# A change to a kernel

A Trainium2 kernel in Tile for eight cores. Each change is traced through the code before it is run; then its result is given, and at the end why.

## The inputs

From the reference program:

~~~python
D_MODEL = 1024
BATCH = 1
SEQ = 1024
DEPTH = 2
N_META = 16
BLOCK = 128
WINDOW = 128
A_HEADS = 8
A_KV_HEADS = 2
A_HEAD_DIM = 64
A_WIDTH = A_HEADS * A_HEAD_DIM
B_HEADS = 8
B_NOPE_DIM = 64
B_ROPE_DIM = 32
B_V_DIM = 64
B_WIDTH = B_HEADS * B_V_DIM
Q_LORA_RANK = 256
KV_LORA_RANK = 128
MIX_WIDTH = A_WIDTH + B_WIDTH
IN_SIZES = (A_WIDTH, A_KV_HEADS * A_HEAD_DIM, A_KV_HEADS * A_HEAD_DIM, A_WIDTH,
            Q_LORA_RANK, KV_LORA_RANK, B_ROPE_DIM, B_WIDTH)
IN_WIDTH = 2 * A_WIDTH + 2 * A_KV_HEADS * A_HEAD_DIM + Q_LORA_RANK + KV_LORA_RANK + B_ROPE_DIM + B_WIDTH
N_BUCKETS = 32
MAX_DISTANCE = 128
ROPE_THETA = 10000.0
EPS = 1e-6
kernel_name = "hymba_swa_mla_hybrid_encoder"
_drawn_inputs = setup_float32
def setup_float32(seed: int = 0) -> dict:
    key = jax.random.key(0)
    ks = jax.random.split(key, 16)
    f32 = jnp.float32
    nrm = lambda k, s, sc: jax.random.normal(k, s, f32) * sc
    gain = lambda k, s: 1.0 + 0.1 * jax.random.normal(k, s, f32)
    return {
        "x": nrm(ks[0], (BATCH, SEQ, D_MODEL), 1.0),
        "meta_tokens": nrm(ks[1], (N_META, D_MODEL), 1.0),
        "rel_bias_table": nrm(ks[2], (N_BUCKETS, A_HEADS), 0.5),
        "norm_in": gain(ks[3], (DEPTH, D_MODEL)),
        "w_in": nrm(ks[4], (DEPTH, D_MODEL, IN_WIDTH), D_MODEL ** -0.5),
        "sink_a": nrm(ks[5], (DEPTH, A_HEADS), 0.5),
        "norm_q_lat": gain(ks[6], (DEPTH, Q_LORA_RANK)),
        "w_uq": nrm(ks[7], (DEPTH, Q_LORA_RANK, B_HEADS * (B_NOPE_DIM + B_ROPE_DIM)), Q_LORA_RANK ** -0.5),
        "norm_kv_lat": gain(ks[8], (DEPTH, KV_LORA_RANK)),
        "w_ukv": nrm(ks[9], (DEPTH, KV_LORA_RANK, B_HEADS * (B_NOPE_DIM + B_V_DIM)), KV_LORA_RANK ** -0.5),
        "norm_out_a": gain(ks[10], (DEPTH, A_WIDTH)),
        "norm_out_b": gain(ks[11], (DEPTH, B_WIDTH)),
        "w_out": nrm(ks[12], (DEPTH, MIX_WIDTH, D_MODEL), MIX_WIDTH ** -0.5),
        "norm_final": gain(ks[13], (D_MODEL,)),
    }
def setup_float32(seed=0):
    import zlib
    import numpy as np
    out = dict(_drawn_inputs(seed))
    spreads = {}
    factors = {'sink_a': 8.0}
    for name, (base, spread) in spreads.items():
        noise = np.random.default_rng([zlib.crc32(name.encode()), seed]).standard_normal(out[name].shape)
        drawn = base * np.exp(spread * noise) if base else spread * noise
        out[name] = __import__('jax').numpy.asarray(drawn.astype(out[name].dtype))
    for name, factor in factors.items():
        out[name] = (out[name] * factor).astype(out[name].dtype)
    return out
def setup_inputs():
    return {k: jnp.asarray(v).astype(jnp.bfloat16) for k, v in setup_float32(0).items()}
~~~

## The kernel

This version passes the check below. Parts that the changes do not touch are left out, as marked.

~~~python
import numpy as np
import ml_dtypes
import concourse.bass as bass
from concourse import mybir
from concourse.replica_groups import dma_engine_bitmask_d2d, dma_engine_bitmask_pcie, get_cc_xor_peer_info
BF = mybir.dt.bfloat16
F32 = mybir.dt.float32
I32 = mybir.dt.int32
ET = mybir.EngineType
AF = mybir.ActivationFunctionType
OP = mybir.AluOpType
AX = mybir.AxisListType
# ... lines 13 to 18 left out
NVEC = SEG3 + 256
# ... lines 20 to 64 left out
def _to_rank0(arm, rank):
    to = get_cc_xor_peer_info(arm.logical - arm.logical % 8 + rank, rank, node_id_4=arm.node_id_4)
# ... lines 67 to 70 left out
class Op:
    def __init__(self, ways, deps, new, use, at, tail):
        self.ways, self.deps, self.new, self.use, self.at, self.tail = ways, list(deps), new, use, at, tail
        self.end = None
class Order:
# ... lines 76 to 79 left out
    def op(self, eng, dur, fn, deps=(), new=None, use=(), at=0, tail=0, alt=None):
        o = Op([(eng, dur, fn)] + ([alt] if alt else []), deps, new, use, at, tail)
        self.ops.append(o)
        for k in tuple(use) + ((new[0],) if new else ()):
            self.users.setdefault(k, []).append(o)
        return o
    def emit(self, o, way, end=0.0):
        if o.new:
            self.tiles[o.new[0]] = self.alloc(o.new[1])
            self.queue[o.new[1]].append(o.new[0])
        way[2]()
        o.eng, o.end = way[0], end
    def now(self, *ops):
        for o in ops:
            self.emit(o, o.ways[0])
    @staticmethod
    def lat(a, b):
        if b == "IF":
            return 700
        if a == "NET":
            return 550
        if b == "NET":
            return 350
        return 200 if a == "PE" and b != "PE" else 0 if a == b else 130
    def run(self):
        todo = [o for o in self.ops if o.end is None]
        prio = {}
        after = {}
        for o in self.ops:
            for d in o.deps:
# ... lines 110 to 116 stand in the diff
        free = {"PE": 0, "ACT": 0, "DVE": 0, "POOL": 0, "NET": 0, "SP": 0, "IF": 0}
        mm = 0
        while todo:
            best = []
            for o in todo:
                if any(d.end is None for d in o.deps):
                    continue
                prev = []
                if o.new:
                    q = self.queue[o.new[1]]
                    nb = self.BUFS[o.new[1]]
                    if len(q) >= nb:
                        prev = self.users[q[-nb]]
                        if any(u.end is None for u in prev):
                            continue
                for w in o.ways:
                    t = max([free[w[0]], o.at] + [d.end + self.lat(d.eng, w[0]) for d in list(o.deps) + prev])
                    best.append((t, t + w[1], o, w))
            if not best:
                num = {id(o): i for i, o in enumerate(self.ops)}
                print("STUCK", {t: [(k, [u.end for u in self.users[k]]) for k in q[-4:]] for t, q in self.queue.items()}, free)
                for o in todo[:400]:
                    nm = [k for k, v in self.users.items() if o in v]
                    print(num[id(o)], o.ways[0][0], nm, [ (num[id(d)], [k for k, v in self.users.items() if d in v], d.ways[0][0]) for d in o.deps if d.end is None])
            first = min(b[0] for b in best)
            t, end, o, w = max((b for b in best if b[0] <= first + 60), key=lambda b: (prio[b[2]], -b[1]))
# ... lines 143 to 147 left out
            if w[0] != "IF" and pe > free["PE"] + 350 and t >= free["PE"] + 300 and all(u.end is not None and u.end < free["PE"] for u in slots):
# ... lines 149 to 151 left out
                self.emit(d, d.ways[0], free["PE"] + 265)
# ... lines 153 to 161 left out
def kernel(tc, ins, outs):
# ... lines 163 to 165 left out
    with ExitStack() as ctx:
# ... lines 167 to 173 left out
        drp = ctx.enter_context(tc.tile_pool(name="drp", bufs=1, space=bass.MemoryType.DRAM))
# ... lines 175 to 229 left out
        def after(insts, other):
# ... lines 231 to 296 left out
        lim = cst.tile([1, 1], F32, name="lim")
        nc.gpsimd.memset(lim[:], 55.0 ** 2)
        nc.gpsimd.memset(VA[:, 0:8, 64:128], 1.0)
        nc.gpsimd.memset(VA[:, 8, :], 0.0)
        nc.gpsimd.memset(VA[0:16, 8, 64:128], 1.0)
        gall = cst.tile([128, 22], F32, name="gall")
        gam = cst.tile([128, 2, 8], BF, name="gam")
        def small_weights():
            g2 = PS("pa")
            nc.tensor.matmul(g2[:, 0:22], lhsT=gr2[:], rhs=ident[0:22, 0:22], start=True, stop=True)
            nc.scalar.copy(gall[:], g2[:, 0:22])
            for l in range(2):
                wuq[l] = cst.tile([128, 2, 128], BF, name=f"wuq{l}")
                wukv[l] = cst.tile([128, 128], BF, name=f"wukv{l}")
            scale_weights(0)
        def scale_weights(l):
            gq_ = gall[:, 0:4].rearrange("p (l k) -> p l k", l=2)
            nc.gpsimd.tensor_scalar_mul(wukv[l][:], wukv_raw[:, l], gall[:, 4 + l:5 + l])
            for k in range(2):
# ... lines 316 to 323 stand in the diff
        bias = cst.tile([128, 8, 402], BF, name="bias")
        biasm = cst.tile([8, 2, 146], BF, name="biasm")
        def bias_tables(vec_d, vec):
            d = [nc.sync.dma_start(out=vec_d[:], in_=vec[:])]
            vt = vec_d[:, :].tensor
            def toep(off, np_, width):
                return bass.AP(vt, off, [[1, np_], [NVEC, 8], [1, width]])
            off_meta = (SEG2 - 143) - ((pid_s >= 1) + (pid_s >= 2)) * 128
            d.append(nc.sync.dma_start(out=bias[:, :, 16:400], in_=toep(SEG2, 128, 384)))
            d.append(nc.sync.dma_start(out=bias[:, :, 0:16], in_=toep(off_meta, 128, 16)))
            for hh in range(4):
                off = (SEG2 + 254 + hh * NVEC) - pid_s * 2
                d.append(nc.sync.dma_start(out=biasm[hh * 2:hh * 2 + 2, :, 0:144], in_=bass.AP(vt, off, [[1, 2], [4 * NVEC, 2], [1, 144]])))
            return d[1:]
        def rsq(out_ap, in_ap, scale, tmp, eps=EPS):
            nc.scalar.activation(tmp, in_ap, AF.Ln, bias=eps, scale=scale)
            nc.scalar.activation(out_ap, tmp, AF.Exp, scale=-0.5)
        grp = ((0, 3), (3, 6), (6, 8))
        def front(sch, l, u, sq, us, sqs, get, at=(0, 0, 0)):
# ... lines 343 to 349 left out
            def blocks(key, tag, js, lhs, rhs, deps):
                ops = []
                for g, (k0, k1) in enumerate(grp):
# ... lines 353 to 357 left out
                    ops.append(op("PE", 67 * len(js) * (k1 - k0), fn, deps=(deps[g] if isinstance(deps[g], list) else [deps[g]]) + ops[-1:], new=(key, tag) if g == 0 else None,
                                  use=() if g == 0 else (key,), at=at[g]))
# ... lines 360 to 362 left out
            pR = blocks(f"fR{l}", "pa", (0,), lambda k, j: wA[l][:, k, 320:448], u, [[get["swap"], pM[0]]] * 3)
# ... lines 364 to 367 left out
            e1 = op("DVE", 200, lambda: nc.vector.tensor_scalar(ee[:], psM()[:, 0:130], EPS / 1024, EPS * EPS, op0=OP.mult, op1=OP.add),
# ... lines 369 to 378 left out
            def root(v, key, n):
                a = op("DVE", 204, lambda: nc.vector.scalar_tensor_tensor(v[:], tile[key][:, 0:130], 1.0 / 256, ee[:], op0=OP.mult, op1=OP.add),
# ... lines 381 to 384 left out
            k1 = op("DVE", 204, lambda: nc.vector.tensor_tensor(csr[64:128], ropek[64:128], r[64:128], op=OP.mult), deps=[r2])
            k2 = op("DVE", 204, lambda: nc.vector.tensor_tensor(krt[64:128], tile[f"fR{l}"][64:128, 0:130], csr[64:128], op=OP.mult),
                    deps=[k1, pR], use=(f"fR{l}",))
            k3 = op("DVE", 204, lambda: nc.vector.tensor_tensor(kr[64:96], krt[64:96], krt[96:128], op=OP.add), deps=[k2])
            k4 = op("DVE", 204, lambda: nc.vector.tensor_tensor(kr[96:128], krt[64:96], krt[96:128], op=OP.add), deps=[k2])
            mK = op("DVE", 204, lambda: nc.vector.tensor_tensor(mine[:, 2], psC()[:, 260:390], vK[:], op=OP.mult), deps=[xK], use=(f"fC{l}",))
            def mq():
                st["sent"] = nc.vector.tensor_tensor(mine[:, 0:2], psC()[:, 0:260].rearrange("p (a t) -> p a t", t=130),
                                                     vQ[:].unsqueeze(1).broadcast_to([128, 2, 130]), op=OP.mult)
            mQ = op("DVE", 340, mq, deps=[xQ], use=(f"fC{l}",))
            def send(name, key, dst, src):
                def fn():
                    b = get["b"]
                    sem = dict(zip(("s1", "s2", "s3", "s4", "s5"), b["cc"].sems))[name]
                    st[name] = st.get(name, 0) + b["cc"].remote_dma_broadcast_einops(dst(b), src, remote_sem=sem, repeat="R p f -> S p R f")
                return fn
            bK = op("POOL", 60, send("s1", "GK", lambda b: b["GK"][:], mine[:, 2]), deps=[mK, get["open"]], tail=9000)
            bR = op("POOL", 60, send("s1", "KA", lambda b: b["KA"][64:128], kr[64:128, :]), deps=[bK, k3, k4], tail=9000)
            bQ = op("POOL", 60, send("s5", "GQ", lambda b: b["GQ"][:], mine[:, 0:2].rearrange("p a t -> p (a t)")), deps=[bR, mQ], tail=6000)
            pK = blocks(f"fK{l}", "ps", (0, 1), lambda k, j: wB[l][:, k, j * 128:(j + 1) * 128], u, [pC, pC, pC])
            m2 = op("DVE", 340, lambda: nc.vector.tensor_tensor(mine2[:], tile[f"fK{l}"][:, 0:260].rearrange("p (a t) -> p a t", t=130),
                                                                r[:].unsqueeze(1).broadcast_to([128, 2, 130]), op=OP.mult), deps=[pK, r2], use=(f"fK{l}",))
            bV = op("POOL", 60, send("s2", "KV", lambda b: KV[:, 1:9], mine2[:].rearrange("p a t -> p (a t)")), deps=[bQ, m2], tail=3000)
# ... lines 408 to 410 left out
        def layer(l, last, sch, st, get):
            T = 128 if last else 130
            op, tile = sch.op, sch.tiles
            b = get["b"]
# ... lines 415 to 425 left out
            for g0 in (0, 2):
                pj = []
                for j in range(2):
                    def qa(g0=g0, j=j):
                        for k in range(8):
                            nc.tensor.matmul(tile[f"qa{g0}"][:, j * T:(j + 1) * T],
                                             lhsT=wC[l][:, k, (g0 + j) * 128:(g0 + j + 1) * 128],
                                             rhs=u[:, k, 0:T], start=(k == 0), stop=(k == 7))
                    pj.append(op("PE", 536, qa, deps=pj[-1:] + (st["us"] if not last else []), new=(f"qa{g0}", "pa") if j == 0 else None,
                                 use=() if j == 0 else (f"qa{g0}",), at=0 if last else 7900))
                dv = []
                for par in range(2):
                    pr = slice(par * 64, par * 64 + 64)
                    dv.append(op("DVE", 340, lambda g0=g0, par=par, pr=pr: get.update(qa=nc.vector.tensor_tensor(
                        QA[g0 * 32:g0 * 32 + 64, g0 * 2:g0 * 2 + 4].rearrange("p (j e) t -> p j e t", e=2)[:, :, par, 0:T],
                        tile[f"qa{g0}"][pr, 0:2 * T].rearrange("p (a t) -> p a t", t=T),
                        r8[pr, 0:T].unsqueeze(1).broadcast_to([64, 2, T]), op=OP.mult)), deps=pj + ([] if last else [st["r8o"]]), use=(f"qa{g0}",)))
                qas[g0 // 2] = dv
            masks = []
            if not last:
                get["wload"] = [get["tbl"](qas[0][0:1])]
                for i, c0 in enumerate((16, 272)):
                    masks.append(op("DVE", 700, lambda i=i, c0=c0: nc.vector.tensor_scalar_add(
                        bias[:, :, c0:c0 + 128], bias[:, :, c0:c0 + 128], edge[:, i:i + 1]), deps=get["wload"], at=get["at_bias"]))
            YG = w1.tile([128, 8, T], BF, name="YG", tag="YG")
            ysq = w1.tile([128, 8, T], BF, name="ysq", tag="ysq")
            ry = w1.tile([128, 2, T], F32, name="ry", tag="ry")
            tmy = w1.tile([128, 2, T], F32, name="tmy", tag="tmy")
            z = w1.tile([128, 8, T], BF, name="z", tag="z")
            ez = w1.tile([128, 8, T], F32, name="ez", tag="ez")
            gate = w1.tile([128, 8, T], BF, name="gate", tag="gate")
            def gates(part, at):
                w0 = part * 4
                zs, mms = [], []
                for g0, n in ((w0, 3), (w0 + 3, 1)):
                    key = f"gate{g0}"
                    def mm(j, key=key, g0=g0):
                        c = (g0 + j) % 4 * 128
                        for k in range(8):
                            nc.tensor.matmul(tile[key][:, j * T:(j + 1) * T], lhsT=(wE if part else wD)[l][:, k, c:c + 128], rhs=u[:, k, 0:T],
                                             start=(k == 0), stop=(k == 7))
                    ms = []
                    for j in range(n):
                        ms.append(op("PE", 540, lambda j=j, mm=mm: mm(j), deps=ms[:1] + (st["us"] if not last else []) + get.get("wload", []), new=(key, "pa") if j == 0 else None,
                                     use=() if j == 0 else (key,), at=at))
                    mms += ms
                    zs.append(op("DVE", 160 + 105 * n, lambda key=key, g0=g0, n=n: nc.vector.tensor_tensor(
                        z[:, g0:g0 + n, :], tile[key][:, 0:n * T].rearrange("p (a t) -> p a t", t=T),
                        r[:, 0:T].unsqueeze(1).broadcast_to([128, n, T]), op=OP.mult), deps=ms, use=(key,)))
# ... lines 475 to 481 stand in the diff
                gm_ = op("DVE", 340, lambda: nc.vector.tensor_tensor(gate[:, c], gate[:, c], z[:, c], op=OP.mult), deps=[e3, zg], tail=7000)
                return mms, zs, [cl, zg, e1, e2, e3, gm_]
            gm = w1.tile([128, 16], BF, name="gm", tag="gm")
            gmo = op("POOL", 137, lambda: nc.gpsimd.tensor_copy(gm[:].rearrange("p (a t) -> p a t", t=2), GK[:, :, 128:130]), deps=[netK])
            kas, qbs = [], []
            for i, (g0, g1) in enumerate(grp):
                n = g1 - g0
                def pk(i=i, g0=g0, g1=g1, n=n):
                    nc.tensor.matmul(tile[f"k{i}"][:, 0:n * 130], lhsT=wukv[l][:], rhs=GK[:, g0:g1, :], start=True, stop=True)
                def pq(i=i, g0=g0, g1=g1, n=n):
                    for k in range(2):
                        nc.tensor.matmul(tile[f"q{i}"][:, 0:n * 130], lhsT=wuq[l][:, k, :], rhs=GQ[:, g0:g1, k * 130:(k + 1) * 130],
                                         start=(k == 0), stop=(k == 1))
                k_ = op("PE", 67 * n, pk, deps=[netK] + get.get("wts", []), new=(f"k{i}", "ps"))
                d, a = ((lambda cp: lambda i=i, g0=g0, g1=g1, n=n: cp(
                    KA[0:64, g0:g1, :], tile[f"k{i}"][0:64, 0:n * 130].rearrange("p (a t) -> p a t", t=130)))(cp_)
                    for cp_ in (nc.vector.tensor_copy, nc.scalar.copy))
                kas.append(op("ACT", 54 + 107 * n, a, deps=[k_], use=(f"k{i}",), alt=("DVE", 60 + 136 * n, d)))
                q_ = op("PE", 134 * n, pq, deps=[netQ] + get.get("wts", []), new=(f"q{i}", "ps"))
                q1 = op("DVE", 68 + 136 * n, lambda i=i, g0=g0, g1=g1, n=n: nc.vector.tensor_tensor(
                    QB[64:128, g0:g1, :], tile[f"q{i}"][64:128, 0:n * 130].rearrange("p (a t) -> p a t", t=130), ropeq[64:128, g0:g1, :],
                    op=OP.mult), deps=[q_], use=(f"q{i}",))
# ... lines 504 to 506 left out
                qbs.append(q2)
# ... lines 508 to 510 left out
            v0 = op("PE", 272, vv, deps=[netK] + get.get("wts", []), new=("vv", "pa"))
# ... lines 512 to 517 left out
            kmo = op("POOL", 137, lambda: nc.gpsimd.tensor_copy(KMt[:, 0:16].rearrange("p (a t) -> p a t", t=2), KA[:, :, 128:130]), deps=kas)
            qmo = None
            if not last:
                qmo = op("POOL", 137, lambda: nc.gpsimd.tensor_copy(qm[:].rearrange("p (a t) -> p a t", t=2), QB[:, :, 128:130]), deps=qbs)
# ... lines 522 to 527 left out
            sk = op("DVE", 610, lambda: nc.vector.tensor_tensor(sqb[0:96, 0], kf, kf, op=OP.mult), deps=kas)
            sq_ = op("DVE", 620, lambda: nc.vector.tensor_tensor(sqb[:, 1], qf, qf, op=OP.mult), deps=qbs)
# ... lines 530 to 538 left out
            n2 = op("DVE", 85, lambda: nc.vector.tensor_reduce(mx[:], tile["nrm"][0:104, 0:20].rearrange("p (a t) -> p a t", a=2), axis=AX.X, op=OP.max),
                    deps=[n1], use=("nrm",))
            n3 = op("PE", 110, turn, deps=[n2], new=("mxt", "pa"))
            n4 = op("DVE", 281, lambda: nc.vector.tensor_reduce(big[:], tile["mxt"][0:1, 0:208].rearrange("p (a t) -> p a t", a=2), axis=AX.X, op=OP.max),
                    deps=[n3], use=("mxt",))
            fl = op("DVE", 130, lambda: nc.vector.scalar_tensor_tensor(flag[:], big[:, 0:1], big[:, 1:2], lim[:], op0=OP.mult, op1=OP.is_gt), deps=[n4])
# ... lines 545 to 552 left out
            kbo = op("POOL", 580, lambda: band(kband, 0), deps=[netV])
            sno = op("POOL", 130, lambda: nc.gpsimd.tensor_copy(bias[:, :, 400:401], snk_b[:, l, :].unsqueeze(2)), at=get["at_bias"])
            vbo = op("POOL", 580, lambda: band(vband, 130), deps=[netV])
            mops = {}
            if not last:
                mops["q"] = op("POOL", 137, lambda: nc.gpsimd.tensor_copy(QM[:].rearrange("p k (a t) -> p (k a) t", t=2), QA[:, :, 128:130]),
                               deps=qas[0] + qas[1])
                mops["k"] = op("POOL", 367, lambda: band0(km, 0), deps=[netV])
                mops["v"] = op("POOL", 367, lambda: band0(vm, 130), deps=[netV])
                mops["s"] = op("POOL", 125, lambda: nc.gpsimd.tensor_copy(biasm[:, :, 144:145], snkm_b[:, l, :].unsqueeze(2)), at=get["at_bias"])
# ... lines 563 to 565 left out
            def unsafe_path():
                unsafe = nc.values_load(flag[0:1, 0:1], engines=(ET.PE, ET.Activation, ET.DVE))
                with tc.If(unsafe != 0):
# ... lines 569 to 579 left out
                    for t in range(8 if last else 9):
# ... lines 581 to 590 left out
                        nc.tensor.matmul(ps[:, 0:nq], lhsT=nm[0:nq].broadcast_to([nq, 128]), rhs=ident[0:nq, 0:nq], start=True, stop=True)
                        nc.scalar.copy(row, ps[96:97, 0:nq])
                    for c in range(2):
# ... lines 594 to 607 left out
                        nc.vector.tensor_tensor(YN[:, 2 * c:2 * c + 2, :], p3[:, :, 0:64], rc[:].unsqueeze(2).broadcast_to([128, 2, 64]), op=OP.mult)
            Fs, Ss, br = [], {}, []
            def latent():
                Vs, Es = {}, {}
                kg = (0, 0, 0, 1, 1, 1, 2, 2)
                for c in range(4):
                    for p in range(5):
# ... lines 615 to 624 left out
                                PTs[c] = wk.tile([128, 9, 256], BF, name="PT", tag="PT")
                            nc.scalar.activation(PTs[c][:, js[0]:js[0] + n, :], tile[key][:, 0:n * 256].rearrange("p (a t) -> p a t", t=256),
                                                 AF.Exp)
                        def v_(c=c, js=js):
                            for j in js:
                                for i in range(2):
                                    nc.tensor.matmul(tile[f"v{c}"][:, i * 65:i * 65 + 65], lhsT=PTs[c][:, j, i * 128:(i + 1) * 128],
                                                     rhs=VA[:, j, 0:65], start=(j == 0 and i == 0), stop=(j == 8), skip_group_check=True)
                        so = op("PE", 131 * n, s_, new=(key, "ps"),
                                deps=([Es[c, p - 1].deps[0]] if p else [Es[c - 1, 4].deps[0]] if c else [])
                                + [qbs[kg[2 * c]], qbs[kg[2 * c + 1]]] + ([kmo] if p == 4 else [kas[kg[js[-1]]]]) + [netK] + br)
                        Ss[c, p] = so
                        Es[c, p] = op("ACT", 50 + 214 * n, e_, deps=[so] + ([Es[c, p - 1]] if p else [Es[c - 1, 4]] if c else [])
                                      + ([Vs[c - 2, 4]] if c > 1 and p == 0 else []), use=(key,))
                        Vs[c, p] = op("PE", 66 * n, v_, deps=[Es[c, p], vam if p == 4 else vao] + ([Vs[c, p - 1]] if p else []),
                                      new=(f"v{c}", "pv") if p == 0 else None, use=(f"v{c}",) if p else ())
                    def f_(c=c):
                        p3 = tile[f"v{c}"][:, 0:130].rearrange("p (a t) -> p a t", t=65)
                        rc = wk.tile([128, 2], F32, name="rc", tag="rc")
# ... lines 644 to 650 stand in the diff
                PTq = w1.tile([128, 9, 16], BF, name="PTq", tag="PTq")
                rq = sm.tile([64, 16], F32, name="rq", tag="rq")
                def m1():
                    for j in range(9):
                        kk = KA[:, j, 0:128] if j < 8 else KMt[:, :]
                        nc.tensor.matmul(tile["bm"][:, j * 16:(j + 1) * 16], lhsT=kk, rhs=qm[:], start=True, stop=True)
                def m2():
                    for j in range(9):
                        nc.tensor.matmul(tile["bo"][:, 0:16], lhsT=VA[:, j, :], rhs=PTq[:, j, :], start=(j == 0), stop=(j == 8))
                o1 = op("PE", 230, m1, new=("bm", "pa"), deps=br + [qmo, kmo])
                o2 = op("ACT", 171, lambda: nc.scalar.activation(PTq[:], tile["bm"][:, 0:144].rearrange("p (a t) -> p a t", t=16), AF.Exp),
                        deps=[o1], use=("bm",))
                o3 = op("PE", 230, m2, deps=[o2, vao, vam], new=("bo", "pa"))
                o4 = op("ACT", 64, lambda: nc.scalar.activation(rq[:], tile["bo"][64:128, 0:16], AF.Ln), deps=[o3], use=("bo",))
                o5 = op("ACT", 107, lambda: nc.scalar.activation(rq[:], rq[:], AF.Exp, scale=-1.0), deps=[o4])
                return op("DVE", 85, lambda: nc.vector.tensor_tensor(YTm[:], tile["bo"][0:64, 0:16].rearrange("p (a t) -> p a t", t=2),
                                                              rq[:].rearrange("p (a t) -> p a t", t=2), op=OP.mult), deps=[o5], use=("bo",), tail=9000)
            YA = w1.tile([128, 4, 130], BF, name="YA", tag="YA")
            P = w1.tile([128, 8, 402], BF, name="P", tag="P")
# ... lines 670 to 674 left out
            def window():
# ... lines 676 to 682 left out
                vd = op("POOL", 550, lambda: nc.gpsimd.tensor_copy(V2[:, :, :, 1, :], V2[:, :, :, 0, :]), deps=[vc])
                ys = []
                for kv in range(2):
                    es, cps = [], []
                    hs = slice(kv * 4, kv * 4 + 4)
                    for h in range(kv * 4, kv * 4 + 4):
# ... lines 689 to 693 left out
                        lo = op("PE", 412, lg, new=(key, "pa"), deps=[kbo, sno] + masks + qas[h // 4], at=get["at_bias"])
                        mo = op("DVE", 482, lambda h=h, key=key: nc.vector.tensor_reduce(
                            nmx[:, h:h + 1], tile[key][:, 0:401], axis=AX.X, op=OP.max, negate=True), deps=[lo], use=(key,))
                        es.append(op("ACT", 571, lambda h=h, key=key: nc.scalar.activation(
# ... lines 698 to 702 left out
                    dgo = op("POOL", 995, lambda hs=hs, dg=dg: nc.gpsimd.tensor_tensor(
                        dg[:], ident.unsqueeze(1).broadcast_to([128, 4, 128]), rden[:, hs].unsqueeze(2).broadcast_to([128, 4, 128]),
                        op=OP.mult), deps=[rd])
                    for hh in range(4):
                        h, key = kv * 4 + hh, f"t{kv * 4 + hh}"
                        def tr(h=h, hh=hh, key=key, dg=dg):
                            for i in range(4):
                                nc.tensor.matmul(tile[key][0:100, i * 128:(i + 1) * 128], lhsT=P[:, h, i * 100:(i + 1) * 100], rhs=dg[:, hh, :],
                                                 start=True, stop=True)
                        to = op("PE", 264, tr, deps=[dgo], new=(key, "pa"))
                        d, a = both(lambda cp, hh=hh, key=key, PTA=PTA: lambda: cp(
                            PTA[:, :, hh, :], tile[key][0:100, :].rearrange("p (a t) -> p a t", t=128)))
                        cps.append(op("DVE", 598, d, deps=[to], use=(key,), alt=("ACT", 478, a)))
                    def pv(kv=kv, PTA=PTA):
                        for i in range(4):
                            nc.tensor.matmul(tile[f"p{kv}"][:, :], lhsT=V2[:, i, kv].rearrange("p a b -> p (a b)"),
                                             rhs=PTA[:, i].rearrange("p a t -> p (a t)"), start=(i == 0), stop=(i == 3))
                    po = op("PE", 1052, pv, deps=cps + [vd], new=(f"p{kv}", "pa"))
                    for par in range(2):
                        pr = slice(par * 64, par * 64 + 64)
# ... lines 723 to 729 stand in the diff
                nmm = sm.tile([8, 2], F32, name="nmm", tag="nmm")
                dm = sm.tile([8, 2], F32, name="dm", tag="dm")
                Pm = wk.tile([8, 2, 146], BF, name="Pm", tag="Pm")
                dgm = wk.tile([8, 2, 8], BF, name="dgm", tag="dgm")
                PTm = wk.tile([72, 2, 2, 8], BF, name="PTm", tag="PTm")
                def vals():
                    for i in range(2):
                        nc.tensor.matmul(tile["mv"][0:72, i * 128:(i + 1) * 128], lhsT=vm[:, i * 72:(i + 1) * 72], rhs=ident, start=True, stop=True)
                def lg():
                    for kv in range(2):
                        o = slice(kv * 146, kv * 146 + 145)
                        nc.tensor.matmul(tile["ml"][0:8, o], lhsT=QM[:, kv, :], rhs=km[:, 0:145], start=True, stop=False)
                        nc.tensor.matmul(tile["ml"][0:8, o], lhsT=swap2[0:8, :], rhs=biasm[:, kv, 0:145], start=False, stop=True)
                def ex():
                    for kv in range(2):
                        nc.scalar.activation(Pm[:, kv, 0:145], tile["ml"][0:8, kv * 146:kv * 146 + 145], AF.Exp, bias=nmm[:, kv:kv + 1],
                                             accum_out=dm[:, kv:kv + 1])
                def dg_():
                    nc.vector.reciprocal(dm[:], dm[:])
                    for kv in range(2):
                        nc.vector.tensor_scalar_mul(dgm[:, kv, :], ident[0:8, 0:8], dm[:, kv:kv + 1])
                def tr():
                    for kv in range(2):
                        for i in range(2):
                            o = (kv * 2 + i) * 8
                            nc.tensor.matmul(tile["mt"][0:72, o:o + 8], lhsT=Pm[:, kv, i * 72:(i + 1) * 72], rhs=dgm[:, kv, :], start=True, stop=True)
                def pv():
                    for kv in range(2):
                        for i in range(2):
                            nc.tensor.matmul(tile["mp"][:, kv * 8:kv * 8 + 8], lhsT=VM[:, i, kv].rearrange("p a b -> p (a b)"), rhs=PTm[:, kv, i, :],
                                             start=(i == 0), stop=(i == 1))
                def ya():
                    for kv in range(2):
                        for par in range(2):
                            pr = slice(par * 64, par * 64 + 64)
                            nc.vector.tensor_copy(YA[pr, kv * 2:kv * 2 + 2, 128:130],
                                                  tile["mp"][pr, kv * 8:kv * 8 + 8].rearrange("p (a e t) -> p a e t", e=2, t=2)[:, :, par, :])
                v1 = op("PE", 132, vals, new=("mv", "pa"), deps=[mops["v"]])
                v2 = op("ACT", 264, lambda: nc.scalar.copy(VM[:, :, :, 0, :], tile["mv"][0:72, 0:256].rearrange("p (a b c) -> p a b c", a=2, b=2)),
                        deps=[v1], use=("mv",))
                v3 = op("POOL", 336, lambda: nc.gpsimd.tensor_copy(VM[:, :, :, 1, :], VM[:, :, :, 0, :]), deps=[v2])
                l1 = op("PE", 600, lg, new=("ml", "pa"), deps=[mops["q"], mops["k"], mops["s"]], at=get["at_bias"])
                l2 = op("DVE", 367, lambda: nc.vector.tensor_reduce(
                    nmm[:], tile["ml"][0:8, 0:292].rearrange("p (a t) -> p a t", t=146)[:, :, 0:145], axis=AX.X, op=OP.max, negate=True),
                    deps=[l1], use=("ml",))
                l3 = op("ACT", 716, ex, deps=[l2], use=("ml",))
                l4 = op("DVE", 420, dg_, deps=[l3])
                l5 = op("PE", 100, tr, deps=[l4], new=("mt", "pa"))
# ... lines 778 to 784 stand in the diff
                    for i in range(4):
                        nc.tensor.matmul(tile["an"][:, 0:T], lhsT=ones[:], rhs=ysq[:, i, :], start=(i == 0), stop=(i == 3))
                o1 = op("DVE", 340, lambda: nc.vector.tensor_tensor(ysq[:, 0:4, :], Y, Y, op=OP.mult), deps=ys)
                o2 = op("DVE", 340, lambda: nc.vector.tensor_tensor(YG[:, 0:4, :], Y, gate[:, 0:4], op=OP.mult), deps=ys + [gated])
                o3 = op("PE", 268, nm, deps=[o1], new=("an", "pa"))
                o4 = op("ACT", 160, lambda: nc.scalar.activation(tmy[:, 0, :], tile["an"][:, 0:T], AF.Ln, bias=EPS, scale=1.0 / 512),
                        deps=[o3], use=("an",))
                o5 = op("ACT", 202, lambda: nc.scalar.activation(ry[:, 0, :], tmy[:, 0, :], AF.Exp, scale=-0.5), deps=[o4])
                return op("DVE", 610, lambda: nc.vector.tensor_tensor(YG[:, 0:4, :], YG[:, 0:4, :], ry[:, 0:1, :].broadcast_to([128, 4, T]), op=OP.mult),
                   deps=[o2, o5])
            mm0, z0, rest0 = gates(0, get["at_gates"][0])
            mm1, z1, rest1 = gates(1, get["at_gates"][1])
            latent()
            ytm = None if last else b_meta()
            ys = window()
            if not last:
                ys += a_meta()
            an = a_norm(ys, rest0[5])
            inc = {}
# ... lines 804 to 812 left out
            x4 = [] if last else [op("POOL", 60, e4, deps=[ytm])]
            x3 = op("POOL", 60, e3, deps=Fs + x4 + br)
# ... lines 815 to 819 left out
            def eps_():
                h_ = nc.vector.tensor_scalar(ssq[:, 1:2], ssq[:, 1:2], 1.0 / 512, EPS, op0=OP.mult, op1=OP.add)
                if not last:
                    after(dmas["D", 1], h_)
# ... lines 824 to 829 left out
            c2 = op("DVE", 335, lambda: nc.vector.scalar_tensor_tensor(junk2[:], half, 1.0, half, op0=OP.mult, op1=OP.mult, accum_out=ssq[:, 1:2]),
                    deps=[net])
            c3 = op("DVE", 69, eps_, deps=[c2] + get.get("lds", []))
            get["c3"] = c3
            c4 = op("ACT", 188, lambda: nc.scalar.activation(ssq[:, 0:1], ssq[:, 0:1], AF.Ln, bias=ssq[:, 1:2], scale=1.0 / 512), deps=[c1, c3])
            c5 = op("ACT", 94, lambda: nc.scalar.activation(ssq[:, 0:1], ssq[:, 0:1], AF.Exp, scale=-0.5), deps=[c4])
            c6 = op("DVE", 163, lambda: nc.vector.tensor_scalar_mul(dgb[:], ident, ssq[:, 0:1]), deps=[c5])
            c7 = op("PE", 264, bt, deps=[c6], new=("bt", "pa"))
            c8 = op("DVE", 602, lambda: nc.vector.tensor_tensor(YG[:, 4:8, 0:128], tile["bt"][:, :].rearrange("p (a t) -> p a t", t=128),
                                                                gate[:, 4:8, 0:128], op=OP.mult), deps=[c7, rest1[5]], use=("bt",))
            yb, ybx = [c8], []
            if not last:
# ... lines 842 to 849 left out
                d0 = op("POOL", 260, mx_, deps=[net])
                d1 = op("DVE", 73, lambda: nc.vector.tensor_tensor(msq, YBx[:], YBx[:], op=OP.mult), deps=[d0])
                d2 = op("DVE", 73, lambda: nc.vector.tensor_tensor(YG[:, 4:8, 128:130], YBx[:], gate[:, 4:8, 128:130], op=OP.mult), deps=[d0, rest1[5]])
# ... lines 853 to 856 left out
                d6 = op("DVE", 77, lambda: nc.vector.tensor_tensor(YG[:, 4:8, 128:130], YG[:, 4:8, 128:130],
                                                                   ry[:, 1:2, 128:130].broadcast_to([128, 4, 2]), op=OP.mult), deps=[d2, d5])
# ... lines 859 to 864 left out
        sq0 = w1.tile([128, 8, 130], BF, name="sq", tag="sq")
        us, sqs = [], []
        for gi, (g0, g1) in enumerate(grp):
            n = g1 - g0
            def turn(gi=gi, g0=g0, g1=g1):
                for k in range(g0, g1):
                    o = (k - g0) * 130
                    nc.tensor.matmul(tile[f"x{gi}"][:, o:o + 128], lhsT=x_sb[:, k * 128:(k + 1) * 128], rhs=ident, start=True, stop=True)
                for k in range(g0, g1):
                    o = (k - g0) * 130
                    nc.tensor.matmul(tile[f"x{gi}"][:, o + 128:o + 130], lhsT=m_sb[0:2, k * 128:(k + 1) * 128], rhs=ident[0:2, 0:2],
                                     start=True, stop=True)
            t_ = op("PE", 160 * n, turn, new=(f"x{gi}", "ps"))
            h_ = op("ACT", 54 + 107 * n, lambda gi=gi, g0=g0, g1=g1, n=n: nc.scalar.copy(
                h0[:, g0:g1, :], tile[f"x{gi}"][:, 0:n * 130].rearrange("p (a t) -> p a t", t=130)), deps=[t_], use=(f"x{gi}",))
            us.append(op("DVE", 68 + 136 * n, lambda g0=g0, g1=g1, n=n: nc.vector.tensor_tensor(
                u0[:, g0:g1, :], h0[:, g0:g1, :], gin[:, 0, g0:g1].unsqueeze(2).broadcast_to([128, n, 130]), op=OP.mult), deps=[h_]))
            sqs.append(op("ACT", 20 + 130 * n, lambda g0=g0, g1=g1: nc.scalar.activation(sq0[:, g0:g1, :], h0[:, g0:g1, :], AF.Square), deps=[h_]))
# ... lines 883 to 889 stand in the diff
        vec = w1.tile([8, NVEC], BF, name="vec", tag="P")
        bvs = []
        for i in range(3):
            c0, c1 = 512 * i, min(NVEC, 512 * i + 512)
            m_ = op("PE", 70 + (c1 - c0) // 3, lambda i=i: bias_mm(i), new=(f"bv{i}", "pa"), at=4000)
            bvs.append(op("ACT", 478, lambda i=i, c0=c0, c1=c1: nc.scalar.copy(vec[:, c0:c1], tile[f"bv{i}"][0:8, 0:c1 - c0]), deps=[m_], use=(f"bv{i}",),
                          alt=("DVE", 598, lambda i=i, c0=c0, c1=c1: nc.vector.tensor_copy(vec[:, c0:c1], tile[f"bv{i}"][0:8, 0:c1 - c0]))))
        def tables():
            after(bias_tables(drp.tile([8, NVEC], BF, name="vec_d"), vec), get0["qa"])
            load_x(0, wD, "D", 768, 1280, "wD")
            load_x(0, wE, "E", 1696, 2208, "wE")
            load_o(0)
        get0["wts"] = [smw]
        get0["tbl"] = lambda qa: op("SP", 0, tables, deps=bvs + [st0["bQ"]] + qa)
        L0 = layer(0, False, sch, st0, get0)
        def loads():
            load_a(1)
            load_x(1, wB, "B", 512, 768, "wB")
            load_x(1, wC, "C", 0, 512, "wC")
            load_x(1, wD, "D", 768, 1280, "wD")
# ... lines 910 to 916 stand in the diff
        hb = cst.tile([128, 8, 128], BF, name="hb")
        us, sqs, hbs = [], [], []
        for bb, (g0, g1) in enumerate(grp):
            n = g1 - g0
            key = f"o{bb}"
            def res(key=key, g0=g0, g1=g1):
                for mt in range(g0, g1):
                    o = (mt - g0) * 130
                    cs = slice(mt * 128, (mt + 1) * 128)
                    nc.tensor.matmul(tile[key][:, o:o + 128], lhsT=x_sb[:, cs], rhs=ident, start=(mt == g0), stop=False, skip_group_check=True)
                    nc.tensor.matmul(tile[key][:, o + 128:o + 130], lhsT=m_sb[0:2, cs], rhs=ident[0:2, 0:2], start=False, stop=False,
                                     skip_group_check=True)
            def proj(e0, key=key, g0=g0, g1=g1):
                for mt in range(g0, g1):
                    o = (mt - g0) * 130
                    for e in range(e0, e0 + 4):
                        nc.tensor.matmul(tile[key][:, o:o + 130], lhsT=wO[0][:, e, mt * 128:(mt + 1) * 128], rhs=YG0[:, e, :], start=False,
                                         stop=(e == 7), skip_group_check=True)
            p3 = lambda key=key, n=n: tile[key][:, 0:n * 130].rearrange("p (a t) -> p a t", t=130)
# ... lines 936 to 938 left out
            us.append(op("DVE", 68 + 136 * n, lambda p3=p3, g0=g0, g1=g1, n=n: nc.vector.tensor_tensor(
                u1[:, g0:g1, :], p3(), gin[:, 1, g0:g1].unsqueeze(2).broadcast_to([128, n, 130]), op=OP.mult), deps=[o3], use=(key,)))
            sqs.append(op("ACT", 54 + 107 * n, lambda p3=p3, g0=g0, g1=g1: nc.scalar.activation(sq1[:, g0:g1, :], p3(), AF.Square),
                          deps=[o3, us[-1]], use=(key,)))
            hbs.append(op("DVE", 60 + 136 * n, lambda p3=p3, g0=g0, g1=g1: nc.vector.tensor_copy(hb[:, g0:g1, :], p3()[:, :, 0:128]),
                          deps=[sqs[-1]], use=(key,)))
        get1 = dict(at_bias=0, at_gates=(0, 0))
        get1["open"] = op("POOL", 60, lambda: get1.update(b=open_layer()), deps=L0["free"])
        get1["swap"] = op("POOL", 460, lambda: swap_a(1), deps=[lds])
# ... lines 948 to 950 left out
        after(dmas["O", 1], st1["sent"])
# ... lines 952 to 961 left out
        for hf in range(2):
# ... lines 963 to 972 left out
            sqs.append(op("ACT", 571, lambda hf=hf: nc.scalar.activation(junk[:], tile[f"f{hf}"][:, :], AF.Square, accum_out=sq2[:, hf:hf + 1]),
# ... lines 974 to 981 left out
        nc.vector.scalar_tensor_tensor(of[:, 0:512], pf[0][:, :], rf[:, 0:1], gfin[:, 0:512], op0=OP.mult, op1=OP.mult)
        nc.vector.tensor_tensor(of[:, 512:1024], of[:, 512:1024], gfin[:, 512:1024], op=OP.mult)
        FO = wop.tile([128, 8, 1024], BF, name="FO", tag="wO")
        with tc.collective(replica_groups=ALL, shared_outs=[FO[:]], sems=7) as cc:
            for arm in tc.SwitchCoreId([ET.Pool], n=256):
                rank = arm.logical % 8
                if rank == 0:
# ... lines 989 to 991 left out
                else:
                    cc.remote_dma(FO[:, rank, :], of[:], remote_sem=cc.sems[rank - 1], **_to_rank0(arm, rank))
# ... lines 994 to 997 left out
~~~

## The check

Each version is built for the chip and then run in the instruction-level simulator with its race detector on. The run must end, and the outputs must be finite and agree with the reference within bounds. A version can fail by a data race, a semaphore race, a deadlock, NaN or inf, wrong values, a read of memory that it has not written, or a refusal by the build. The simulator fills memory that was never written with NaN and refuses most reads of bytes that still belong to an earlier tile. Tile gives a tile its slot at its first write; tiles of one tag take their slots in the order in which the code first writes them, while other ready work may be reordered; a deadlock over slots is found when the kernel is built.

## Change 1, to the kernel above

~~~diff
--- before.py
+++ after.py
@@ -110,7 +110,7 @@
                 after.setdefault(d, []).append(o)
         def rank(o):
             if o not in prio:
-                prio[o] = o.ways[0][1] + max([o.tail] + [rank(n) + self.lat(o.ways[0][0], n.ways[0][0]) for n in after.get(o, ())])
+                prio[o] = o.ways[0][1] + o.tail + max([0] + [rank(n) + self.lat(o.ways[0][0], n.ways[0][0]) for n in after.get(o, ())])
             return prio[o]
         for o in todo:
             rank(o)
@@ -316,8 +316,7 @@
                 nc.gpsimd.tensor_scalar_mul(wuq[l][:, k, 0:96], wuq_raw[:, l, k, :], gq_[:, l, k:k + 1])
             nc.gpsimd.tensor_copy(wuq[l][:, :, 96:112], wuq[l][:, :, 80:96])
             nc.gpsimd.tensor_copy(wuq[l][:, :, 112:128], wuq[l][:, :, 64:80])
-            if l == 0:
-                return
+        def gammas():
             for part in range(2):
                 nc.gpsimd.tensor_copy(gam[:, :, part * 4:part * 4 + 4],
                                       gall[:, 6 + part * 8:14 + part * 8].rearrange("p (l k) -> p l k", l=2))
@@ -475,7 +474,7 @@
                 c = slice(w0, w0 + 4)
                 cl = op("DVE", 340, lambda: nc.vector.tensor_scalar_max(ez[:, c], z[:, c], -80.0), deps=zs)
                 zg = op("POOL", 1010, lambda: nc.gpsimd.tensor_tensor(
-                    z[:, c], z[:, c], gam[:, l, c].unsqueeze(2).broadcast_to([128, 4, T]), op=OP.mult), deps=[cl])
+                    z[:, c], z[:, c], gam[:, l, c].unsqueeze(2).broadcast_to([128, 4, T]), op=OP.mult), deps=[cl] + get.get("gam", []))
                 e1 = op("ACT", 527, lambda: nc.scalar.activation(ez[:, c], ez[:, c], AF.Exp, scale=-1.0), deps=[cl])
                 e2 = op("ACT", 527, lambda: nc.scalar.activation(ez[:, c], ez[:, c], AF.Ln, bias=1.0), deps=[e1])
                 e3 = op("ACT", 527, lambda: nc.scalar.activation(gate[:, c], ez[:, c], AF.Exp, scale=-1.0), deps=[e2])
@@ -644,7 +643,7 @@
                         nc.vector.reciprocal(rc[:], p3[:, :, 64])
                         nc.vector.tensor_tensor(YN[:, 2 * c:2 * c + 2, :], p3[:, :, 0:64],
                                                           rc[:].unsqueeze(2).broadcast_to([128, 2, 64]), op=OP.mult)
-                    Fs.append(op("DVE", 410, f_, deps=[Vs[c, 4]], use=(f"v{c}",), tail=2500))
+                    Fs.append(op("DVE", 410, f_, deps=[Vs[c, 4]], use=(f"v{c}",)))
                     if c == 1:
                         br.append(op("IF", 0, unsafe_path, deps=[fl] + Fs + ([qmo] if qmo else [])))
             def b_meta():
@@ -723,7 +722,7 @@
                         d, a = both(lambda cp, kv=kv, par=par, pr=pr: lambda: cp(
                             YA[pr, kv * 2:kv * 2 + 2, 0:128],
                             tile[f"p{kv}"][:, :].rearrange("p (i e t) -> p i e t", i=2, e=2)[pr, :, par, :]))
-                        ys.append(op("DVE", 331, d, deps=[po], use=(f"p{kv}",)))
+                        ys.append(op("DVE", 331, d, deps=[po], use=(f"p{kv}",), tail=2500))
                 return ys
             def a_meta():
                 VM = w1.tile([72, 2, 2, 2, 64], BF, name="VM", tag="VM")
@@ -778,7 +777,7 @@
                 l6 = op("DVE", 98, lambda: nc.vector.tensor_copy(PTm[:], tile["mt"][0:72, 0:32].rearrange("p (a b c) -> p a b c", a=2, b=2)),
                         deps=[l5], use=("mt",))
                 l7 = op("PE", 100, pv, deps=[l6, v3], new=("mp", "pa"))
-                return [op("DVE", 276, ya, deps=[l7], use=("mp",))]
+                return [op("DVE", 276, ya, deps=[l7], use=("mp",), tail=2500)]
             def a_norm(ys, gated):
                 Y = YA[:, :, 0:T]
                 def nm():
@@ -883,7 +882,7 @@
         get0 = dict(b=bufs0, swap=op("DVE", 204, lambda: swap_a(0), at=2730), open=op("POOL", 0, lambda: None), at_bias=16400, at_gates=(19500, 22700))
         st0 = front(sch, 0, u0, sq0, us, sqs, get0, at=(1500, 2730, 2730))
         smw = op("POOL", 2900, small_weights, at=5400)
-        bvc = {}
+        get0["gam"] = [op("POOL", 260, gammas, deps=[smw], at=9500)]
         def bias_mm(i):
             c0, c1 = 512 * i, min(NVEC, 512 * i + 512)
             nc.tensor.matmul(tile[f"bv{i}"][0:8, 0:c1 - c0], lhsT=tab[:], rhs=oneh[:, c0:c1], start=True, stop=True)
@@ -910,7 +909,7 @@
             load_x(1, wE, "E", 1696, 2208, "wE")
         lds = op("SP", 0, loads, deps=[L0["x3"]])
         get0["c3"].deps.append(lds)
-        sc1 = op("POOL", 2900, lambda: scale_weights(1), at=26000)
+        sc1 = op("POOL", 2650, lambda: scale_weights(1), at=26000)
         YG0 = L0["YG"]
         u1 = wk.tile([128, 8, 130], BF, name="u", tag="u")
         sq1 = w1.tile([128, 8, 130], BF, name="sq", tag="sq")
~~~

### Trace

1. Hunks, in order.
 - (a) `rank`: `o.tail` is now added to the path length instead of being one candidate of the `max`. This can reorder every emission.
 - (b) `scale_weights` loses its `l == 0` return, and the `gam` copies move to a new `gammas()`. Buffers: `gam` [128,2,8] BF, `gall` [128,22] F32.
 - (c) `zg` gains `get.get("gam", [])`.
 - (d) `Fs` loses `tail=2500`.
 - (e) The window `ys` copies gain `tail=2500`.
 - (f) The `a_meta` result `ya` gains `tail=2500`.
 - (g) `bvc = {}` goes, and a POOL op `gammas` with `deps=[smw], at=9500` is stored in `get0["gam"]`.
 - (h) `sc1` has duration 2650 instead of 2900.

 No shape, PSUM tile, semaphore or pool tag is new.

2. Does `gammas` read and write defined bytes? `gall` is [128,22]. Part 0 reads columns 6..13 and part 1 reads 14..21, each viewed as (l=2, k=4). The destinations are `gam[:, :, 0:4]` and `gam[:, :, 4:8]`. Together they cover all 2×8 columns for both layers. `gall` is filled by `nc.scalar.copy(gall[:], g2[:, 0:22])` inside `small_weights`, the body of `smw`, which `gammas` lists as a dependency. Both operands are SBUF, so the Trainium skill's rule that GpSimd cannot touch PSUM is met. The first writes precede the copies in emitted order, and Tile adds the ACT-to-POOL wait from that order.

3. Is `gam` written before `zg` reads it? For layer 0, `get0["gam"] = [...]` executes before `L0 = layer(0, False, sch, st0, get0)`, so both `gates` calls find one op in the list. `run` skips an op while `any(d.end is None for d in o.deps)`. The copies are therefore emitted before either `zg`, and the old reliance on `sc1` at 26000 disappears. For layer 1, `get1` has no such key, so the list is empty. `layer` begins with `b = get["b"]`, while `get1["b"]` appears only when the `open` op's lambda is emitted. A run must therefore have emitted that op before layer 1 can be built. The `open` op depends on `L0["free"]`, whose contents are not printed. The `st1["sent"]` read right after the left-out lines also needs the first run to have finished. That run's todo list contains `gammas`, so layer 1 reads finished data.

4. Does `scale_weights` still do its other work? `small_weights` calls it with 0 after creating `wuq[l]` and `wukv[l]` for both layers. `sc1` calls it with 1 at 26000. `smw` is eligible from 5400. `sc1` has no dependency on it, so order rests on time. POOL would have to withhold `smw` for 20 µs. Its rank includes the whole chain through `wts`, `k_`, `q_` and latent attention, far above 2650. Layer 0 needs `smw` before any `kas`, so `sc1` cannot realistically overtake it. `sc1` writes only layer 1 tiles. The shorter duration matches the removed copies, and durations only steer the scheduler's choices.

5. Does the new `rank` terminate and compare sanely? A leaf gives duration + tail + `max([0])`. A chain such as `bK` (9000), `bR` (9000), `bQ` (6000), `bV` (3000) now sums its tails, giving over 27000 at `bK`. The POOL chain is ordered by dependencies: `bR` needs `bK`, `bQ` needs `bR`, `bV` needs `bQ`. The sends keep one sequence on every core, so remote semaphore counts see the same order.

6. Can the new order jam PSUM slots? For an op with `new`, `run` looks at `users[q[-nb]]` and refuses while any has `end is None`. A slot is thus reused only after its last reader is emitted. A cycle would need a live tile whose remaining reader waits for another tile of the same tag.
 - `qa`: PE pair, then DVE readers.
 - `gate`: PE, then `zs`, with no further tile.
 - `t`: `to` then its copy.
 - `p{kv}`: allocated only after all `cps` are emitted.
 - `mv`, `ml`, `mt`, `mp`: one reader group each.
 - `bm` to `o2`, `bo` to `o4` and the last multiply: ACT or DVE only.
 - `v{c}` in `pv`: held while `ps` score tiles cycle, a different tag.

 Most printed tiles drain without another tile of their own tag; `bt` does not, since its reader `c8` also waits for `rest1[5]`, behind gate tiles of the same tag. The pool depths and some front and collective tiles are left out.

7. Can moved ops break a dependency that was only an order in time? One place is `l1`, which reads `biasm` columns 0:144 but lists only `mops`. Those columns come from DMAs in `tables`, which depends on `bvs`, `bQ` and the first `qas`. `l1` needs `mops["q"]`, hence all `qas`, and `mops["k"]`, hence `netV`, the arrival after the `bV` stage. What remains is `bvs`: three short matmuls eligible at 4000, whose rank runs through `tables`, `masks`, `lo` and the whole window, now with tails added. `l1` starts no earlier than 16400. No printed priority puts `bvs` behind that.

8. Second place: `lds` loads layer 1 `wD` and `wE` after `x3`, while layer 0 `gates` matmuls have no dependency toward `x3`. If a matmul followed the load on a shared slot, the load would wait for it or the build would jam. `gm_` has `tail=7000`, and under addition that raises every gate matmul, through `zs`, `cl`, `e1` to `gm_`, by 7000 over its downstream. Latent ops gain nothing comparable, and `Fs` loses 2500. The gates become eligible at 19500 and 22700, and both moves push them ahead of `x3`. The extra `gammas` dependency costs nothing, since it is eligible at 9500. The load helpers are left out.

9. Does `vec` share tag `P` safely with the window tile? `vec` is first written by `bvs`. `P` is first written after `lo`, which needs `masks`, then `tables`, then all `bvs`. The order is enforced by dependencies, and the DMA reader of `vec` is emitted inside `tables`.

10. Hunks (d) to (f) change no body. `x3` still lists `Fs`, and the `IF` op still waits for the first two `Fs` and `fl`. `a_norm` still waits for all `ys`. `f_` writes `YN` before `x3` sends it, by dependency. Removing `bvc` leaves no printed reader of that name.

11. Weighing: no certain fault appears. The riskiest new access is layer 0's read of `gam` in `zg`, closed by `deps=[cl] + get.get("gam", [])` with `gammas` depending on `smw`. What remains is the global reordering, where time-based orders (step 8 most of all) could flip or an unseen tile could jam. The priorities move those in the safe direction, so a pass is expected.

Verdict before the run: it passes the check (chance of passing: 83 in 100).

### Result

The version passed the check.

## Why change 1 passed

A near version read memory that it had not written, or went out of bounds:

~~~text
concourse.bass_interp.WorkerFailure: Worker process crashed during simulation: 1 (exit code 1), 2 (exit code 1), 3 (exit code 1), 4 (exit code 1), 5 (exit code 1), 6 (exit code 1), 7 (exit code 1), 8 (exit code 1)
Worker 1 raised RuntimeError: Attempt to read data for sbuf tensor gam_214 (id: 41) accessed memory that's uninitialized
(The other workers' errors are in this exception's `raised`, and on stderr.)
~~~

From that version to this one:

~~~diff
--- before.py
+++ after.py
@@ -317,6 +317,5 @@
             nc.gpsimd.tensor_copy(wuq[l][:, :, 96:112], wuq[l][:, :, 80:96])
             nc.gpsimd.tensor_copy(wuq[l][:, :, 112:128], wuq[l][:, :, 64:80])
-            if l == 0:
-                return
+        def gammas():
             for part in range(2):
                 nc.gpsimd.tensor_copy(gam[:, :, part * 4:part * 4 + 4],
@@ -476,5 +475,5 @@
                 cl = op("DVE", 340, lambda: nc.vector.tensor_scalar_max(ez[:, c], z[:, c], -80.0), deps=zs)
                 zg = op("POOL", 1010, lambda: nc.gpsimd.tensor_tensor(
-                    z[:, c], z[:, c], gam[:, l, c].unsqueeze(2).broadcast_to([128, 4, T]), op=OP.mult), deps=[cl])
+                    z[:, c], z[:, c], gam[:, l, c].unsqueeze(2).broadcast_to([128, 4, T]), op=OP.mult), deps=[cl] + get.get("gam", []))
                 e1 = op("ACT", 527, lambda: nc.scalar.activation(ez[:, c], ez[:, c], AF.Exp, scale=-1.0), deps=[cl])
                 e2 = op("ACT", 527, lambda: nc.scalar.activation(ez[:, c], ez[:, c], AF.Ln, bias=1.0), deps=[e1])
@@ -884,5 +883,5 @@
         st0 = front(sch, 0, u0, sq0, us, sqs, get0, at=(1500, 2730, 2730))
         smw = op("POOL", 2900, small_weights, at=5400)
-        bvc = {}
+        get0["gam"] = [op("POOL", 260, gammas, deps=[smw], at=9500)]
         def bias_mm(i):
             c0, c1 = 512 * i, min(NVEC, 512 * i + 512)
@@ -911,5 +910,5 @@
         lds = op("SP", 0, loads, deps=[L0["x3"]])
         get0["c3"].deps.append(lds)
-        sc1 = op("POOL", 2900, lambda: scale_weights(1), at=26000)
+        sc1 = op("POOL", 2650, lambda: scale_weights(1), at=26000)
         YG0 = L0["YG"]
         u1 = wk.tile([128, 8, 130], BF, name="u", tag="u")
~~~

The risky access is the read of `gam[:, l, c]` in layer 0's `zg`. In the kernel before the change, the `gam` copies sat behind `if l == 0: return`, so only `scale_weights(1)` in `sc1` (`at=26000`) wrote `gam`, and `zg` had `deps=[cl]` alone. Only the emission order of the time model put `sc1` ahead of `zg`; no dependency did.

The new `rank` adds `o.tail` to the path, and `tail=2500` moves from `Fs` to `ys` and `ya`; both can change that order. The near version has these changes too. It differs from the passing version only in keeping `if l == 0: return` with the copies inside `scale_weights`, in `deps=[cl]` alone for `zg`, in `bvc = {}` instead of the `gammas` op, and in giving `sc1` a duration of 2900. Its run stopped with "Attempt to read data for sbuf tensor gam_214 (id: 41) accessed memory that's uninitialized". `zg` is the only printed op that reads `gam`, so the run points to layer 0's `zg` emitted before `sc1`; the message names no instruction.

Here `zg` has `deps=[cl] + get.get("gam", [])`, and `get0["gam"]` is set before `layer(0, ...)` is called. `run` skips an op while `any(d.end is None for d in o.deps)`, so `gammas` is emitted first. It lists `smw`, whose body fills `gall`. Tile then orders the accesses from emitted order.

The deciding rule is that Tile tracks dependencies in the order in which `emit` calls the lambdas, so a write emitted after its reader protects nothing. The message agrees with it.

On a chip. No chip run of this version is shown, and a pass in the simulator leaves that open.

The trace in hindsight. The forecast was right, and step 3 decided it: `gammas` must be emitted before either `zg`, and "the old reliance on `sc1` at 26000 disappears". Step 2 closed the contents: columns 6..13 and 14..21 fill both layers of `gam`.

One sentence of step 8 is false by the printed code: "Latent ops gain nothing comparable". The latent ops of `c` 0 and 1 lead through `Fs`, the `IF` op in `br` and `o1` to the last op of `b_meta`, whose `tail=9000` is now added to their paths as well. The claims of steps 8 and 11 that the priorities move in the safe direction are therefore weaker than stated.

Step 4 (`sc1` against `smw`), step 7 (`l1` against `bvs`) and step 8 (layer 0 `gates` against `lds`) rested on estimated priorities. The pass settles them for this emission only. Steps 6 and 8 also leaned on left-out pool depths and load helpers.

To carry over. When a change alters the priorities of a scheduler that emits ops in modelled time order, check each read whose writer is ordered only by `at` or rank; give the reader an explicit dependency on the op that writes its bytes.
